# A change to a kernel

A Trainium2 kernel in raw Bass. Each change is traced through the code before it is run; then its result is given, and at the end why.

## The inputs

From the reference program:

~~~python
D_MODEL = 1024
BATCH = 1
SEQ = 1024
DEPTH = 1
M_WIDTH = D_MODEL
M_HEADS = 4
M_HEAD_DIM = M_WIDTH // M_HEADS
M_CHUNK = 128
CONV_WIDTH = 4
A_GROUPS = ((128, 1), (512, 4), (2048, 16))
N_GROUPS = 3
A_HEADS_PER_GROUP = 4
A_HEAD_DIM = 128
A_OUT_WIDTH = A_HEADS_PER_GROUP * A_HEAD_DIM
A_QKV_WIDTH = N_GROUPS * A_OUT_WIDTH
A_BLOCK = 128
ROPE_DIM = A_HEAD_DIM // 4
ROPE_THETA = 500000.0
NORM_EPS = 1e-6
NEG_INF = -1e30
IN_SPLITS = (M_WIDTH, M_WIDTH, M_WIDTH, M_WIDTH, M_WIDTH, 2 * M_HEADS, A_QKV_WIDTH, A_QKV_WIDTH, A_QKV_WIDTH, A_OUT_WIDTH, D_MODEL, D_MODEL)
IN_WIDTH = 5 * M_WIDTH + 2 * M_HEADS + 3 * A_QKV_WIDTH + A_OUT_WIDTH + 2 * D_MODEL
kernel_name = 'hybrid_mlstm_dilated_attn_block'
_drawn_inputs = setup_inputs
def setup_inputs(seed: int = 0) -> dict:
    key = jax.random.key(seed)
    ks = jax.random.split(key, 12)
    f32 = jnp.float32
    nrm = jax.random.normal
    x = nrm(ks[0], (BATCH, SEQ, D_MODEL), f32)
    pre_norm_w = 1.0 + 0.05 * nrm(ks[1], (DEPTH, D_MODEL), f32)
    w_in = nrm(ks[2], (DEPTH, D_MODEL, IN_WIDTH), f32) * D_MODEL ** -0.5
    b_if = jnp.concatenate([0.1 * nrm(ks[3], (DEPTH, M_HEADS), f32), jnp.linspace(3.0, 6.0, M_HEADS, dtype=f32)[None, :] + 0.1 * nrm(ks[4], (DEPTH, M_HEADS), f32)], axis=-1)
    conv_w = nrm(ks[5], (DEPTH, CONV_WIDTH, 2 * M_WIDTH), f32) * CONV_WIDTH ** -0.5
    conv_b = 0.01 * nrm(ks[6], (DEPTH, 2 * M_WIDTH), f32)
    m_norm_w = 1.0 + 0.05 * nrm(ks[7], (DEPTH, M_WIDTH), f32)
    w_proj_m = nrm(ks[8], (DEPTH, M_WIDTH, D_MODEL), f32) * M_WIDTH ** -0.5
    w_proj_a = nrm(ks[9], (DEPTH, A_OUT_WIDTH, D_MODEL), f32) * A_OUT_WIDTH ** -0.5
    w_out = nrm(ks[10], (DEPTH, D_MODEL, D_MODEL), f32) * D_MODEL ** -0.5
    post_norm_w = 1.0 + 0.05 * nrm(ks[11], (DEPTH, D_MODEL), f32)
    return {'x': x, 'pre_norm_w': pre_norm_w, 'w_in': w_in, 'b_if': b_if, 'conv_w': conv_w, 'conv_b': conv_b, 'm_norm_w': m_norm_w, 'w_proj_m': w_proj_m, 'w_proj_a': w_proj_a, 'w_out': w_out, 'post_norm_w': post_norm_w}
def setup_inputs(seed=0):
    import zlib
    import numpy as np
    out = dict(_drawn_inputs(seed))
    spreads = {}
    factors = {'conv_b': 8.0}
    for name, (base, spread) in spreads.items():
        noise = np.random.default_rng([zlib.crc32(name.encode()), seed]).standard_normal(out[name].shape)
        drawn = base * np.exp(spread * noise) if base else spread * noise
        out[name] = jnp.asarray(drawn.astype(out[name].dtype))
    for name, factor in factors.items():
        out[name] = (out[name] * factor).astype(out[name].dtype)
    return out
~~~

## The kernel

This version passes the check below. Parts that the changes do not touch are left out, as marked.

~~~python
from contextlib import ExitStack
import numpy as np
from concourse import mybir
from concourse.alu_op_type import AluOpType as ALU
ACT = mybir.ActivationFunctionType
AX = mybir.AxisListType
F32 = mybir.dt.float32
F32R = mybir.dt.float32r
BF16 = mybir.dt.bfloat16
P = 128
DM = 1024
S = 1024
KT = DM // P
NT = S // P
# ... lines 15 to 21 left out
EPS = 1e-6
NEG = -1.0e30
ASCALE = float(AD) ** -0.5
C_QM, C_KM, C_VM, C_OM, C_ZM = (i * DM for i in range(5))
C_IF = 5 * DM
C_QA = C_IF + 2 * MH
C_KA = C_QA + NG * AOUT
C_VA = C_KA + NG * AOUT
C_ZA = C_VA + NG * AOUT
C_GM = C_ZA + AOUT
C_GA = C_GM + DM
RING = 4
# ... lines 34 to 40 stand in the diff
    "P2": ("A12", "B21", "c"),
    "P6": ("S2", "T2", "a"),
    "P5": ("S1", "T1", "b"),
    "P7": ("S3", "T3", "a"),
    "P4": ("A22", "T4", "a"),
    "P3": ("S4", "B22", "b"),
}
WHOLE = "PA"
BLOCKS = ("B11", "B21", "B22", "T1", "T2", "T3", "T4")
SUMS = ("S1", "S2", "S3", "S4")
HEAD_PAIRS = ((("k", 0), ("v", 0)), (("q", 0), ("v", 1)), (("k", 1), ("q", 1)),
              (("k", 2), ("v", 2)), (("z", 0), ("q", 2)))
# ... lines 53 to 58 left out
FREED = ("B11", "B21", "T2", "T1")
class Tile:
    def __init__(self, kind, head=0, part=0):
        self.kind, self.head, self.part = kind, head, part
# ... lines 63 to 82 left out
def plan_products(first, count):
    seq = [(first, "P1")]
    for p in range(first, first + count):
        seq += [(p, n) for n in ("P2", "P6", "P5") if (p, n) not in seq]
        if p + 1 == first + count:
            seq.append((p, "P7"))
        elif p:
            seq += [(p, "P7"), (p + 1, "P1")]
        else:
            seq += [(1, "P1"), (0, "P7"), (1, "P2")]
        seq += [(p, "P4"), (p, "P3")]
# ... lines 94 to 97 left out
def slot_tiles(i):
    g = SLOT_UNIT[i]
    first = SLOT_UNIT.index(g)
# ... lines 101 to 107 left out
def hybrid_kernel(nc, x, w_in, w_if, w_pm, w_pa, w_out, b_gate, conv_wt, conv_bt, pre_wt, m_wt, post_w,
# ... lines 109 to 112 left out
    NM = len(pairs)
    seq = plan_products(0, NP) + [(t, WHOLE) for t in range(KT)] + plan_products(NP, NM - NP)
    NK = len(seq)
    NY = NM + (NT - YD) // 2
    pairs += [Pair("y", i, Tile("y", 0, YD + 2 * i), Tile("y", 0, YD + 2 * i + 1)) for i in range(NY - NM)]
    seq += plan_products(NM, NY - NM)
    no = {v: i for i, v in enumerate(seq)}
    FIRST_M = next(p for p in range(NP) if pairs[p].kind != "att")
    pair_of = {(q.kind, q.head): p for p, q in enumerate(pairs) if q.kind not in ("att", "y")}
    def att_pair(h, kind, g):
        return 5 * h + next(i for i, two in enumerate(HEAD_PAIRS) if (kind, g) in two)
    NSTEP = NK + 6
    base_of = [7 * p for p in range(NP)] + [no[p, "P2"] - 1 for p in range(NP, NM)]
# ... lines 126 to 128 left out
    for t in range(KT):
        weights_at[no[t, WHOLE] - 4 if t else no[0, WHOLE] - 9].append(("whole", t))
    for p in range(NP, NM):
        weights_at[max(no[KT - 2, WHOLE] - 2 + p - NP, base_of[p] - 10)].append(("pair", p))
    sums_at = {base_of[p] - (3 if p > 1 else 2): p for p in range(1, NM)}
    third_at = {base_of[p] - (2 if p > 1 else 0): p for p in range(1, NM)}
    fourth_at = {base_of[p] + 1: p for p in range(1, NM)}
# ... lines 136 to 156 left out
    for h in range(AH):
        base = 35 * h
        for i, s in enumerate(SLOT_AT):
            items[base + s + 3].append(("pv", h, i))
        for i, s in enumerate(SLOT_AT):
# ... lines 162 to 167 left out
        for i, s in enumerate(SLOT_AT):
# ... lines 169 to 192 left out
    for h, (first, gap) in enumerate(((177, 3.25), (203, 4.375), (238, 4.375), (273, 3.5))):
# ... lines 194 to 208 left out
        kind, at = pairs[p].kind, 7 * p
# ... lines 210 to 241 left out
    W0 = no[0, WHOLE]
# ... lines 243 to 247 left out
    for at, b in ((0, "B11"), (1, "B21"), (3, "T2"), (3, "T1"), (4, "T3"), (5, "T4"), (6, "B22")):
# ... lines 249 to 251 left out
    for at, b, i in ((1, "T1", 0), (1, "T1", 1), (2, "T2", 0), (2, "T2", 1), (2, "T3", 0), (3, "T3", 1),
                     (4, "T4", 0), (4, "T4", 1)):
        dve_late[W0 + at].append(("hm_sum", b, i))
    for at, b, i in ((3, "B11", 0), (3, "B11", 1), (4, "B21", 0), (5, "B21", 1), (5, "T2", 0), (5, "T2", 1),
                     (6, "T1", 0), (6, "T1", 1), (6, "T3", 0), (7, "T3", 1), (7, "T4", 0), (7, "T4", 1),
# ... lines 257 to 262 left out
    for at, b in ((0, "B11"), (0, "T1"), (0, "B22"), (2, "B21")):
        sp_late[W0 + at].append(("hm_in", b))
    for v in range(2 * KT):
        p, o = NP + v // 4, v % 4
        done = base_of[p] + (2, 5, 7, 8)[o]
        if v < 4:
            sp_late[W0 + v + 7].append(("quarter_in", v))
        if v + 4 < 2 * KT:
            sp_late[done + 1].append(("quarter_in", v + 4))
    last = NM - 1
    for i, (b, name) in enumerate(zip(FREED, ("P1", "P2", "P6", "P5"))):
        at = no[last, name] + 1
        sp_late[at].append(("out_in", i))
        for j in range(2):
# ... lines 277 to 283 stand in the diff
    act_late[NK].append(("merged_hi", 0, 1))
    dve_late[NK].append(("merged_lo", 0, 1))
    ring_no, ring_by = {}, {}
    keep_no = {}
    taken = {"dve": 0, "act": 0}
    def fill(key, by):
        ring_no[key] = len(ring_no)
        taken[by] += 1
        ring_by[key] = (by, taken[by])
    for s in range(NSTEP):
        for it in items[s]:
# ... lines 295 to 321 left out
    low_dve = [k in (4, 6, 7) or name in ("P7", "P3") for k, (_, name) in enumerate(seq)]
    low_count = [(mine, low_dve[:k + 1].count(mine)) for k, mine in enumerate(low_dve)]
    conv_no = {v: i for i, v in enumerate(
        (p, j) for p, j in sorted(tmp_no, key=lambda v: tmp_no[v]) if pairs[p].kind != "mz")}
    def tmp_before(p, j):
        uses = sorted(tmp_no, key=lambda v: tmp_no[v])
        before = [i for i, v in enumerate(uses[:tmp_no[p, j]]) if tmp_at[v] == tmp_at[p, j]]
# ... lines 329 to 336 left out
    with ctx:
        def at(name, shape, dt, offset):
            return nc.alloc_sbuf_tensor_at(name, shape, dt, offset=offset)
        A_H = (nc.sbuf_base + 63) // 64 * 64
        BLK = 4 * HALF * 4
        A_W = A_H + 2 * len(BLOCKS) * BLK
        A_P = A_W + 40960
        A_T = A_P + 64000
        A_M = A_T + 4096
        h_hi = {b: at(f"hi_{b}", [P, 4, HALF], F32R, A_H + i * BLK) for i, b in enumerate(BLOCKS)}
        h_lo = {b: at(f"lo_{b}", [P, 4, HALF], F32R, A_H + (len(BLOCKS) + i) * BLK) for i, b in enumerate(BLOCKS)}
        h_sum = {b: at(f"sum_{b}", [P, 4, HALF], F32, A_H + (len(BLOCKS) + i) * BLK)
                 for i, b in enumerate(BLOCKS) if b in ("B22", "T1", "T3", "T4")}
        raw = [at(f"raw{i}", [P, 2, KT, P], F32, A_W + i * 8192) for i in range(2)]
        s1_sb = at("s1_sb", [P, 4, P], F32, A_W + 16384)
        s2_sb = at("s2_sb", [P, 4, P], F32, A_W + 18432)
        w_hi_ring = [at(f"w_hi{i}", [P, 4, P], F32R, A_W + 20480 + i * 4096) for i in range(RING)]
        w_lo_ring = [at(f"w_lo{i}", [P, 4, P], F32R, A_W + 22528 + i * 4096) for i in range(RING)]
        snap = [at(f"snap{i}", [P, HALF], F32, A_W + 36864 + i * 2048) for i in range(2)]
        tw = [at("tw0", [P, 2, 2, KT, P], F32R, A_W), at("tw1", [P, 2, 2, KT, P], F32R, A_W + 20480)]
# ... lines 357 to 368 left out
        A_S = A_P + 39424
        qo_sb = [at(f"qo{i}", [P, S], F32, A_S if i == 0 else A_Q + (i - 1) * 4096) for i in range(4)]
        k_sb = [at(f"k{i}", [P, S], F32, A_S + (4096, 8192, 20480)[i]) for i in range(NG)]
        vr_sb = at("vr_sb", [P, S], F32, A_S + 12288)
        v_sb = [at("v0_sb", [P, S], F32, A_S + 16384), at("v1_sb", [P, S], F32, A_P + 23040)]
        x_sb = at("x_sb", [P, NT, DM], F32, A_Q)
        h_sum["T2"] = at("sum_T2", [P, 4, HALF], F32, A_Q + 8192)
        b_sb = at("b_sb", [P, KT, HALF], F32, A_P)
        iw = at("iw", [P, KT, P], F32R, A_P + 20992)
        diag = at("diag", [P, NT, P], F32, A_H + (len(BLOCKS) + BLOCKS.index("T3")) * BLK)
        x_junk = at("x_junk", [P, DM], F32, A_P + 59904)
# ... lines 380 to 389 left out
        stage = [at(f"stage{i}", [P, 2, S], F32, A_S + i * 8192) for i in range(3)]
# ... lines 391 to 410 left out
        hm_raw = {b: at(f"hm_raw_{b}", [P, 4, HALF], F32, A_H + (len(BLOCKS) + BLOCKS.index(b)) * BLK) for b in BLOCKS}
        merged = at("merged", [P, KT, S], F32, A_P)
        gst = [at(f"gst{i}", [P, S], F32, A_S + 8192 + i * 4096) for i in range(4)]
        pm_sb = at("pm_sb", [P, 2, S], F32, A_S)
        out_hi = [at(f"out_hi{i}", [P, 2, DM], F32R, A_H + BLOCKS.index(b) * BLK) for i, b in enumerate(FREED)]
        out_lo = [at(f"out_lo{i}", [P, 2, DM], F32R, A_H + (len(BLOCKS) + BLOCKS.index(b)) * BLK)
                  for i, b in enumerate(FREED)]
        out_raw = [at(f"out_raw{i}", [P, 2, DM], F32, A_H + (len(BLOCKS) + BLOCKS.index(b)) * BLK)
                   for i, b in enumerate(FREED)]
        merged_at = (A_W, A_W + 8192)
        merged_hi = [at(f"merged_hi{i}", [P, KT, P], F32R, a) for i, a in enumerate(merged_at)]
        merged_lo = [at(f"merged_lo{i}", [P, KT, P], F32R, a + 4096) for i, a in enumerate(merged_at)]
        t_at = {"T1": (A_H + BLOCKS.index("T3") * BLK, A_H + (len(BLOCKS) + BLOCKS.index("T3")) * BLK),
                "T3": (A_H + BLOCKS.index("T4") * BLK, A_H + (len(BLOCKS) + BLOCKS.index("T4")) * BLK),
                "T2": (A_H + BLOCKS.index("B22") * BLK, A_H + (len(BLOCKS) + BLOCKS.index("B22")) * BLK),
                "T4": (A_S + 8192, A_S + 16384)}
        t_less = {b: at(f"t_less_{b}", [P, 4, HALF], F32, t_at[b][0]) for b in ("T1", "T3")}
# ... lines 428 to 434 stand in the diff
        pos[0] = A_M
        ident = small("ident", [P, P], F32)
        tril = small("tril", [P, P], F32)
        mask_sb = small("mask_sb", [P, 3 * P], BF16, 2)
        cols = small("cols", [P, 4, MH, NT], F32)
        decay = small("decay", [P, MH, NT], F32)
        cw = small("cw", [P, 16, 4], F32)
        cb = small("cb", [P, 16], F32)
        prew = small("prew", [P, KT], F32)
        mw = small("mw", [P, KT], F32)
        bg = small("bg", [MH * NT, 2], F32)
# ... lines 446 to 470 left out
        hm_dram = nc.dram_tensor("hm_spill", [DM, S], F32).ap()
# ... lines 472 to 497 left out
        hm_in = {b: sem(f"hm_in_{b}") for b in ("B11", "B21", "T1", "B22")}
# ... lines 499 to 501 left out
        y_out = [sem(f"y_out{i}") for i in range(4)]
# ... lines 503 to 508 left out
        block_in = {b: sem(f"block_in_{b}") for b in ("T1", "T2", "T3", "T4")}
        block_sum, block_hi, block_lo, block_low = (sem(n) for n in ("block_sum", "block_hi", "block_lo", "block_low"))
# ... lines 511 to 544 left out
        att_lo, hm_sum, hm_lo = sem("att_lo"), sem("hm_sum"), sem("hm_lo")
        pa_done, gated, mg_done, mg_lo = sem("pa_done"), sem("gated"), sem("mg_done"), sem("mg_lo")
        w_out_lo = sem("w_out_lo")
        y_read, y_done = sem("y_read"), sem("y_done")
# ... lines 549 to 554 left out
        def sum_wait(eng, p, name):
            i = SUMS.index(name)
            eng.wait_ge(s12_done if i < 2 else s34_done, 2 * p + i % 2 + 1)
        def blocks_of(p):
            if pairs[p].kind == "y":
                first, second = (merged[:, :, q.part * P:(q.part + 1) * P] for q in pairs[p].tiles)
# ... lines 561 to 570 left out
        def block_wait(eng, b):
            eng.wait_ge(block_low if b in ("T1", "T3") else block_lo, 1 if b in ("T1", "T2") else 2)
        def operand(p, name):
            a11, a12, a21, a22 = blocks_of(p)
            return {"A11": a11, "A12": a12, "A22": a22, "S1": s1_sb[:], "S2": s2_sb[:], "S3": a21, "S4": s2_sb[:],
# ... lines 576 to 579 left out
        def low_wait(eng, k):
            by_dve, count = low_count[k]
            eng.wait_ge(lo_dve if by_dve else lo_pool, count)
        def raw_wait(eng, p, j):
            if pairs[p].kind == "y":
                eng.wait_ge(mg_done, 16)
                return
            if p == 0 and j == 0:
                eng.wait_ge(w0_in, 16)
            eng.wait_ge(raw_in[p % 2][j], 16 * (p // 2 + 1 + (KT // 2 if p >= NP else 0)))
        def whole_wait(eng, t):
            for j in range(2):
                eng.wait_ge(raw_in[t % 2][j], 16 * (NP // 2 + t // 2 + 1))
        def copied(eng, kt):
            eng.wait_ge(b_done, COPY_ORDER.index(kt) + 1)
# ... lines 595 to 599 left out
        def stage_left(eng, p):
            i, before = slot_count(p)
            eng.wait_ge(stage_out[i], 16 * (before + 1))
        def place(p, j):
            t = pairs[p].tiles[j]
            if pairs[p].kind == "y":
                return y_sb[t.part][:], 1
# ... lines 607 to 613 left out
                return vr_sb[:], DIL[t.part]
            if t.kind == "q":
                return qo_sb[(NG * t.head + t.part) % 4][:], DIL[t.part]
            return z_sb[:], 1
        def half_view(tile, d, half):
            n = HALF // d
            return tile.rearrange("p (r u) -> p r u", r=d)[:, :, half * n:(half + 1) * n]
        def token_view(tile, d):
            return tile.rearrange("p (u r) -> p r u", r=d)
        def place_wait(eng, p, j):
            t = pairs[p].tiles[j]
# ... lines 625 to 630 stand in the diff
                else:
                    eng.wait_ge(mg_done, 4 * (p - NP))
            elif pairs[p].kind != "att":
                i, before = slot_count(p)
                if before:
                    eng.wait_ge(stage_out[i], 16 * before)
                elif i == 0:
                    eng.wait_ge(comb, NG * (AH - 1))
                    eng.wait_ge(pe_ring, ring_no["scores", AH - 1, 3] + 1)
                elif i == 1:
                    eng.wait_ge(pe_ring, ring_no["scores", AH - 1, 7] + 1)
                else:
                    eng.wait_ge(pe_keep, keep_no["pv", AH - 1, 7] + 1)
                    eng.wait_ge(pe_ring, ring_no["scores", AH - 1, 9] + 1)
            elif t.kind == "k":
                if h:
                    eng.wait_ge(pe_ring, ring_no["scores", h - 1, (3, 7, 9)[g]] + 1)
            elif t.kind == "v":
                if h or g:
                    hp, gp = (h, g - 1) if g else (h - 1, NG - 1)
                    eng.wait_ge(pe_ring, ring_no["vT", hp, gp, 1] + 1)
            elif t.kind == "q":
                i = NG * h + g - 4
                if i >= 0:
                    eng.wait_ge(comb, i + 1)
                else:
                    if g == 2:
                        eng.wait_ge(if_out, 64)
            elif t.kind == "z":
                if h:
                    eng.wait_ge(att_out, 16 * h)
                else:
                    eng.wait_ge(g_out, 16)
                    eng.wait_ge(pe_ring, ring_no["cols",] + 1)
        def ring_taken(eng, key):
            by, count = ring_by[key]
            eng.wait_ge(ring_dve if by == "dve" else ring_act, count)
        def prob_part(h, i):
            return prob[:, (NSLOT * h + i) % 2, :]
        def hm_slot(h, n):
            return hm_sb[:, (NT * h + n) % HM_SLOTS, :]
        def two_tiles(t, i):
            return t[:, 2 * i:2 * i + 2, :]
        def pa_slot(t):
            return (side, side, proj, proj, proj, proj, side, side)[t][:, t % 2, :]
# ... lines 676 to 682 stand in the diff
                if t.kind in ("k", "q", "v"):
                    return {"q": C_QA, "k": C_KA, "v": C_VA}[t.kind] + t.part * AOUT + t.head * AD
                if t.kind == "z":
                    return C_ZA + t.head * AD
                if t.kind == "pm":
                    return t.part * P
                if t.kind == "gate":
                    return (C_GA + t.part * P) if t.part < KT else (C_GM + (t.part - KT) * P)
                first = {"mq": C_QM, "mk": C_KM, "mv": C_VM, "mo": C_OM, "mz": C_ZM}[t.kind]
                return first + t.head * MD + t.part * P
            def weights(p, j):
# ... lines 694 to 699 left out
            def whole_weights(t):
                if t < 2:
                    low_wait(sp, no[NP - 2 + t, "P4"])
                    low_wait(sp, no[NP - 2 + t, "P3"])
                else:
                    low_wait(sp, no[t - 2, WHOLE])
# ... lines 706 to 709 left out
            def next_weights(what, i):
# ... lines 711 to 713 left out
                if i in (NP, NP + 1):
                    low_wait(sp, no[KT - 2 + i - NP, WHOLE])
                else:
                    low_wait(sp, no[i - 2, "P4"])
                    low_wait(sp, no[i - 2, "P3"])
                weights(i, 0)
                weights(i, 1)
            def tail_piece(it):
# ... lines 722 to 727 left out
                elif what == "hm_in":
                    b = it[1]
                    rows, cols_ = {"B11": (0, 0), "T1": (0, 1), "B21": (1, 0), "B22": (1, 1)}[b]
                    name = {"B11": "P1", "B21": "P2", "T1": "P5", "B22": "P3"}[b]
                    sp.wait_ge(pe_prod, no[NP - 1, name] + 1)
# ... lines 733 to 749 left out
                elif what == "quarter_in":
# ... lines 751 to 759 left out
                    for c, src in enumerate((KT + t, t)):
                        sp.dma_start(gst[v % 4][:, half_of(c)], gate_dram[src][:, half_of(half)]).then_inc(gst_in[v % 4], 16)
                elif what == "out_in":
                    i = it[1]
                    sp.wait_ge(pe_prod, no[NM - 1, ("P1", "P2", "P6", "P5")[i]] + 1)
                    sp.dma_start(out_raw[i][:], w_out[2 * i * P:(2 * i + 2) * P, :].rearrange("(k p) c -> p k c", p=P)
                                 ).then_inc(out_in[i], 16)
                elif what == "block_in":
# ... lines 768 to 770 left out
                    if b == "T4":
                        sp.wait_ge(mg_done, 16)
                    else:
                        sp.wait_ge(pe_prod, no[NM - 1, {"T1": "P7", "T3": "P4", "T2": "P3"}[b]] + 1)
                    first, less = {"T1": (w[0, 1], w[0, 0]), "T3": (w[0, 1], w[1, 1]), "T2": (w[1, 1], None),
                                   "T4": (w[1, 0], None)}[b]
# ... lines 777 to 779 left out
                elif what == "post_in":
                    sp.wait_ge(pe_prod, no[KT - 1, WHOLE] + 1)
                    sp.dma_start(pw_sb[:], post_w.partition_broadcast(P)).then_inc(pw_in, 16)
            def piece(it):
# ... lines 784 to 806 left out
                elif what == "rope_in":
# ... lines 808 to 811 left out
                    for j, kind in enumerate("kq"):
# ... lines 813 to 822 left out
                elif what == "rope_out":
# ... lines 824 to 826 left out
                    for j, into in enumerate((k_sb[g], qo_sb[r % 4])):
# ... lines 828 to 868 left out
                elif what == "spill":
# ... lines 870 to 876 left out
                    first = 2 * ("mq", "mk", "mv", "mo").index(kind)
# ... lines 878 to 928 left out
            for dst, src in ((bg, b_gate), (cw, conv_wt), (cb, conv_bt), (mw, m_wt), (tril, c_tril),
                             (mask_sb, c_mask)):
                into = dst[:].bitcast(mybir.dt.uint16) if dst is mask_sb else dst[:]
                sp.dma_start(into, src).then_inc(const_in, 16)
            sp.wait_ge(h_sum_done, 16)
            sp.wait_ge(h_ready["B11"], 4)
            sp.wait_ge(h_ready["B21"], 4)
            for r in range(2):
                rope_table(r)
            for k in range(NSTEP):
                for what, i in weights_at[k]:
                    next_weights(what, i)
# ... lines 941 to 953 stand in the diff
                if i < NT - 1:
                    sp.dma_start(out[t * P:(t + 1) * P, :], y_sb[t][:]).then_inc(y_out[t % 4], 16)
                else:
                    for half in range(2):
# ... lines 958 to 965 stand in the diff
        def _(g):
            TT = nc.gpsimd.tensor_tensor
            def add(p, name):
                a11, _, a21, a22 = blocks_of(p)
                if name == "S1":
                    raw_wait(g, p, 1)
                    if p:
                        low_wait(g, no[p - 1, "P5" if p > 1 else "P3"])
                    ins = TT(s1_sb[:], a21, a22, ALU.add)
                else:
                    raw_wait(g, p, 0)
                    sum_wait(g, p, "S1")
                    if p:
                        low_wait(g, no[p - 1, "P3"])
                    ins = TT(s2_sb[:], s1_sb[:], a11, ALU.subtract)
                ins.then_inc(s12_done, 1)
# ... lines 982 to 1014 left out
            for j in range(2):
                g.wait_ge(h_hi_done, j + 1)
                g.wait_ge(h_sum_done, 2 * j + 2)
                h_low("T2", j)
            low(3)
            for k in range(NSTEP):
                if k and k + LEAD < NK and not low_dve[k + LEAD]:
                    low(k + LEAD)
                if k in sums_at:
                    add(sums_at[k], "S1")
                    add(sums_at[k], "S2")
                for it in pool_late[k]:
                    what = it[0]
                    if what == "norm":
                        h = it[1]
                        g.wait_ge(mean_sq, MS_M + h + 1)
                        TT(mrs[:], msq[:, h % 2], halfneg[:], ALU.pow).then_inc(root, 1)
            def y_root(i):
                t = i if i < YD else i + 1 - 2 * ((i - YD) % 2)
# ... lines 1034 to 1040 stand in the diff
            def y_parts(p):
                add(p, "S1")
                add(p, "S2")
            y_parts(NM)
            for k in range(NK, NK + LEAD + 1):
                if not low_dve[k]:
                    low(k)
            y_root(0)
            block_low_part("T1")
            y_root(1)
            block_low_part("T3")
            for i in range(2, YD):
                y_root(i)
            for k in range(NK, len(seq)):
# ... lines 1055 to 1064 stand in the diff
        def _(pe):
            def work(key):
                i = ring_no[key]
                if i >= BANKS:
                    ring_taken(pe, ring_key[i - BANKS])
                elif i == 0:
                    copied(pe, 2)
                else:
                    pe.wait_ge(h_sum_done, 6 + i)
                return bank[i % BANKS]
            def whole_tile(t, wh, wl):
# ... lines 1076 to 1126 left out
            def product(k):
# ... lines 1128 to 1134 left out
                if p >= NM and b in t_hi:
# ... lines 1136 to 1142 left out
                elif name == "P5" and p:
# ... lines 1144 to 1146 left out
                elif name == "P7":
                    pe.wait_ge(u2_done, p + 1)
                elif name == "P4":
                    pe.wait_ge(u3_done, p + 1)
                elif name == "P3":
                    pe.wait_ge(c22_done, p + 1)
                first = name in ("P1", "P2", "P5")
                for kt in range(4):
                    if p == 0 and b == "T2" and kt >= 2:
# ... lines 1156 to 1161 left out
                    for i, (w, m) in enumerate(((wh, mh), (wh, ml_), (wl, mh))):
# ... lines 1163 to 1165 left out
            def gate_tokens(half):
# ... lines 1167 to 1170 left out
                else:
                    parts = [(kt, name) for name, o in (("B11", 0), ("T1", 0), ("B22", 4)) for kt in range(o, o + 4)]
                for i, (kt, name) in enumerate(parts):
# ... lines 1174 to 1193 left out
            def weigh(h, i):
# ... lines 1195 to 1199 left out
                for j, (n, m, at_) in enumerate(tiles):
# ... lines 1201 to 1214 left out
            def gate_columns():
                pe.wait_ge(rows_ready, 1)
                b = work(("cols",))
                for a, r in enumerate((r_b, r_t, r_dec, r_m)):
# ... lines 1219 to 1284 left out
            def second_half(kt):
                i = HT2_ORDER.index(kt)
# ... lines 1287 to 1302 left out
            for k in range(NSTEP):
# ... lines 1304 to 1327 left out
                if k < NK:
# ... lines 1329 to 1331 left out
            for t in range(YD):
                output_tile(t)
            for k in range(NK, len(seq)):
                product(k)
        @block.scalar
        def _(act):
# ... lines 1338 to 1357 left out
            def after(k):
                p, name = seq[k]
                if name not in ("P1", "P6", "P7", "P4"):
# ... lines 1361 to 1371 left out
                elif name == "P7":
# ... lines 1373 to 1378 left out
            def merged_high(t, part):
# ... lines 1380 to 1385 left out
                if t < 2:
                    low_wait(act, no[NM - 2 + t, "P4"])
                    low_wait(act, no[NM - 2 + t, "P3"])
                else:
                    act.wait_ge(pe_y, 2 * t - 2)
                A(merged_hi[t % 2][:, rows_, :], merged[:, rows_, t * P:(t + 1) * P], ACT.Copy, scale=0.5).then_inc(mg_hi, 1)
            def y_squares(t, half):
# ... lines 1393 to 1395 left out
                A(y_junk[:], y_slot(t)[:, half_of(half)], ACT.Square, scale=DM ** -0.5,
                  accum_out=ysq[:, t, half:half + 1]).then_inc(row_sq, 1)
            def pair_squares(k):
                p, name = seq[k]
                j, half, done = {"P2": (0, 0, c11_done), "P7": (1, 1, c22_done), "P4": (1, 0, c21_done),
                                 "P3": (0, 1, c12_done)}[name]
                t = pairs[p].tiles[j].part
                act.wait_ge(done, p + 1)
                squares[0] += 1
                act.wait_ge(row_sq, SQ_Y + squares[0] - 1)
                A(y_junk[:], y_sb[t][:, half_of(half)], ACT.Square, scale=0.5 * DM ** -0.5,
# ... lines 1407 to 1413 stand in the diff
                if t:
                    act.wait_ge(row_sq, t)
                A(tmp[0][:], x_sb[:, t, :], ACT.Square, scale=DM ** -0.5, accum_out=ssq[:, t:t + 1]).then_inc(row_sq, 1)
            def first_high(kt):
                b, j = ("B11", kt) if kt < 4 else ("B21", kt - 4)
                act.wait_ge(pe_ht, kt + 1)
                A(h_hi[b][:, j, :], ht1_bank[kt], ACT.Copy, scale=prew[:, kt:kt + 1]).then_inc(b1_hi, 1)
            def first_copy(kt):
                b, j = ("B11", kt) if kt < 4 else ("B21", kt - 4)
                act.wait_ge(h_ready[b], j + 1)
                A(b_sb[:, kt, :], ht1_bank[kt], ACT.Copy, scale=prew[:, kt:kt + 1]).then_inc(b_done, 1)
# ... lines 1425 to 1456 left out
            h_high("T2", 0, 2)
            high(3)
            h_high("T2", 1, 4)
            second_half(2)
            h_high("T2", 2, 6)
            second_half(3)
            h_high("T2", 3, 8)
            for j in range(4):
                h_high("T1", j, 2 * j + 1)
# ... lines 1466 to 1471 left out
            for j in range(4):
                h_high("T3", j, 9 + j)
            high(7)
            after(5)
            for j in range(4):
                h_high("T4", j, 13 + j)
            high(8)
            ACT_EARLY, HIGH_EARLY = (2, 5), 8
            def piece(it):
# ... lines 1481 to 1560 left out
                    h, part = it[1:]
                    act.wait_ge(m_fac, h + 1)
                    for n in range(4 * part, 4 * part + 4):
                        ins = A(hm_slot(h, n), hm_slot(h, n), ACT.Copy, scale=mfac[:, n:n + 1])
                    ins.then_inc(m_norm, 1)
                elif what == "att_hi":
                    i = it[1]
                    act.wait_ge(att_in, 16)
                    A(two_tiles(at_hi, i), two_tiles(at_raw, i), ACT.Copy).then_inc(att_hi, 1)
                elif what == "hm_hi":
                    b, i = it[1:]
# ... lines 1572 to 1578 stand in the diff
                    act.wait_ge(out_in[i], 16)
                    A(out_hi[i][:, j, :], out_raw[i][:, j, :], ACT.Copy).then_inc(w_out_hi, 1)
                elif what == "merged_hi":
                    merged_high(*it[1:])
            for k in range(NSTEP):
                if 1 < k <= NK and k - 1 not in ACT_EARLY:
                    after(k - 1)
                for it in items[k]:
                    what = it[0]
                    if what == "pv":
                        h, i = it[1:]
# ... lines 1590 to 1639 left out
                if HIGH_EARLY < k + LEAD < NK:
                    high(k + LEAD)
                for it in items[k]:
                    if it[0] == "scores":
                        h, i = it[1:]
                        g, tiles, _ = slot_tiles(i)
                        ring_taken(act, it)
                        for j, (n, m, at_) in enumerate(tiles):
                            v = prob_part(h, i)[:, at_ * P:(at_ + m) * P]
                            ins = A(v, v, ACT.Exp, bias=ml[:, h % 2, g, n, 0:1], scale=-1.0,
                                    accum_out=ml[:, h % 2, g, n, 1:2])
                        ins.then_inc(p_exp, 1)
                for it in act_late[k]:
                    piece(it)
            for part in range(2):
# ... lines 1655 to 1666 stand in the diff
                after(k)
                if k + LEAD > NK + LEAD and k + LEAD < len(seq):
                    high(k + LEAD)
                if name in ("P2", "P7", "P4", "P3"):
                    pair_squares(k)
        @block.vector
        def _(dve):
            steps = [0]
            def step(ins):
                ins.then_inc(v_step, 1)
                steps[0] += 1
# ... lines 1678 to 1680 left out
            def quarter(v):
# ... lines 1682 to 1686 left out
                if v == 0:
                    dve.wait_ge(pe_prod, no[KT - 1, WHOLE] + 1)
                STT(mine, two[:, half_of(0)], 1.0, mine, ALU.add, ALU.mult).then_inc(gated, 1)
                dve.wait_ge(gated, v + 1)
                TT(merged[:, t, half_of(half)], mine, two[:, half_of(1)], ALU.add).then_inc(mg_done, 1)
            def after(k):
                p, name = seq[k]
                if name == "P2":
# ... lines 1695 to 1700 left out
                    if NP <= p < NM:
                        dve.wait_ge(c11_done, p + 1)
                        quarter(4 * (p - NP))
                elif name == "P7":
# ... lines 1705 to 1709 left out
                    if NP <= p < NM:
                        dve.wait_ge(c22_done, p + 1)
                        quarter(4 * (p - NP) + 1)
                elif name == "P4" and NP <= p < NM:
# ... lines 1714 to 1719 left out
                elif name == "P3":
# ... lines 1721 to 1725 left out
                    if NP <= p < NM:
                        dve.wait_ge(c12_done, p + 1)
                        quarter(4 * (p - NP) + 3)
            def rope(h, g):
# ... lines 1730 to 1733 left out
                step(V.stream_shuffle(rope_y[:].rearrange("p a b -> p (a b)"), rope_x[:].rearrange("p a b -> p (a b)"),
                                      list(range(16, 32)) + list(range(16))))
# ... lines 1736 to 1774 left out
            def add(p, name):
                a11, a12, a21, _ = blocks_of(p)
                if name == "S3":
                    sum_wait(dve, p, "S1")
                    raw_wait(dve, p, 0)
                    ins = TT(a21, a21, a11, ALU.subtract)
                else:
                    low_wait(dve, no[p, "P6"])
                    ins = TT(s2_sb[:], a12, s2_sb[:], ALU.subtract)
                ins.then_inc(s34_done, 1)
# ... lines 1785 to 1790 left out
            def merged_low(t, part):
                merged_parts.append((t, part))
                dve.wait_ge(mg_hi, len(merged_parts))
                rows_ = slice(0, KT) if t >= 2 else slice(6, KT) if part else slice(0, 6)
                STT(merged_lo[t % 2][:, rows_, :], merged[:, rows_, t * P:(t + 1) * P], 0.5,
                    merged_hi[t % 2][:, rows_, :].bitcast(F32), ALU.mult, ALU.subtract).then_inc(mg_lo, 1)
            def tail_piece(it):
# ... lines 1798 to 1803 left out
                elif what == "hm_sum":
                    b, i = it[1:]
                    part = {c: two_tiles(hm_raw[c], i) for c in BLOCKS}
                    if b == "T1":
                        dve.wait_ge(hm_in["T1"], 16)
                        dve.wait_ge(hm_in["B11"], 16)
                        ins = TT(part["T1"], part["T1"], part["B11"], ALU.subtract)
                    elif b == "T2":
                        dve.wait_ge(hm_in["B22"], 16)
                        dve.wait_ge(hm_sum, i + 1)
                        dve.wait_ge(pe_prod, no[NP - 1, "P6"] + 1)
                        ins = TT(part["T2"], part["B22"], part["T1"], ALU.subtract)
                    elif b == "T3":
                        dve.wait_ge(hm_sum, 2 + i + 1)
                        dve.wait_ge(pe_prod, no[NP - 1, "P7"] + 1)
                        ins = TT(part["T3"], part["B11"], part["T2"], ALU.subtract)
                    else:
                        dve.wait_ge(hm_in["B21"], 16)
                        dve.wait_ge(pe_prod, no[NP - 1, "P4"] + 1)
                        ins = TT(part["T4"], part["B21"], part["T2"], ALU.subtract)
                    ins.then_inc(hm_sum, 1)
                elif what == "hm_lo":
                    b, i = it[1:]
                    dve.wait_ge(hm_hi, hm_hi_no[b, i])
                    dve.wait_ge(hm_sum, 6 + i + 1 if b in ("B21", "T2") else 4 + i + 1)
                    TT(two_tiles(h_lo[b], i), two_tiles(hm_raw[b], i), two_tiles(h_hi[b], i).bitcast(F32), ALU.subtract
                       ).then_inc(hm_lo, 1)
                elif what == "merged_lo":
                    merged_low(*it[1:])
# ... lines 1833 to 1925 left out
            def late_square(t):
# ... lines 1927 to 1929 left out
                V.tensor_tensor_reduce(out=x_junk[:], in0=x_sb[:, t, :], in1=x_sb[:, t, :], scale=1.0 / DM, scalar=EPS,
# ... lines 1931 to 1939 left out
            def second_half(j):
                dve.wait_ge(pe_ht, KT + 2 * j + 1)
                copied(dve, j)
                STT(h_sum["T1"][:, j, :], ht2_bank[j], prew[:, j:j + 1], b_sb[:, j, :], ALU.mult, ALU.subtract
# ... lines 1944 to 1946 left out
                STT(h_sum["T2"][:, j, :], ht2_bank[4 + j], prew[:, 4 + j:5 + j], h_sum["T1"][:, j, :],
                    ALU.mult, ALU.subtract).then_inc(h_sum_done, 1)
            def third_sum(j):
                dve.wait_ge(h_sum_done, 2 * j + 2)
                TT(h_sum["T3"][:, j, :], b_sb[:, j, :], h_sum["T2"][:, j, :], ALU.subtract).then_inc(h_sum_done, 1)
            def fourth_sum(j):
                copied(dve, 4 + j)
                dve.wait_ge(h_sum_done, 2 * j + 2)
                TT(h_sum["T4"][:, j, :], b_sb[:, 4 + j, :], h_sum["T2"][:, j, :], ALU.subtract
# ... lines 1956 to 1981 left out
            for j in (2, 3):
                h_low("T2", j, j + 1, h_ready_late)
            add(0, "S3")
            for j in range(4):
                h_low("T1", j, 4 + j + 1, h_ready["T1"])
# ... lines 1987 to 1995 left out
            sums_and_low("T3", third_sum, 12)
            low(6)
            low(7)
            sums_and_low("T4", fourth_sum, 16)
# ... lines 2000 to 2082 left out
            for k in range(NSTEP):
                if k and k <= NK and k - 1 not in DVE_EARLY:
                    after(k - 1)
                if k in third_at:
                    add(third_at[k], "S3")
# ... lines 2088 to 2101 left out
                if 8 < k + LEAD < NK and low_dve[k + LEAD]:
# ... lines 2103 to 2105 left out
            def result(t):
                for half in range(2):
                    columns = half_of(half)
                    dve.wait_ge(row_sq, SQ_Y + 2 * t + half + 1)
                    if half:
                        STT(ysum[:, t:t + 1], ysq[:, t, 0:1], EPS, ysq[:, t, 1:2], ALU.add, ALU.add).then_inc(mean_sq, 1)
                    elif t == 0:
                        dve.wait_ge(pw_in, 16)
                        dve.wait_ge(mg_done, 16)
                    elif t >= 2:
                        dve.wait_ge(y_out[t % 4 - 2], 16)
                    TT(y_sb[t][:, columns], y_slot(t)[:, columns], pw_sb[:, columns], ALU.mult).then_inc(y_read, 1)
                dve.wait_ge(y_read, 2 * t + 2)
                dve.wait_ge(root, ROOT_Y + t + 1)
                dve.wait_ge(x_in[t], 32)
                with_x(t, slice(0, KT))
            def with_x(t, part):
                rows_ = y_sb[t][:].rearrange("p (k c) -> p k c", c=P)[:, part, :]
                STT(rows_, rows_, yrs[:, t:t + 1], x_slot(t)[:, part, :], ALU.mult, ALU.add).then_inc(y_done, 1)
            def pair_result(p, j, at_):
                t = pairs[p].tiles[j].part
                last = at_ == NT - 1
                first, second = (0, 3) if j == 0 else (1, 2)
                dve.wait_ge(row_sq, SQ_Y + 2 * YD + 4 * (p - NM) + second + 1)
                STT(ysum[:, t:t + 1], ysq[:, t, 0:1], EPS, ysq[:, t, 1:2], ALU.add, ALU.add).then_inc(mean_sq, 1)
                columns = half_of(1) if j == 0 else slice(0, DM)
                step(STT(y_sb[t][:, columns], y_sb[t][:, columns], 0.5, pw_sb[:, columns], ALU.mult, ALU.mult))
                dve.wait_ge(root, ROOT_Y + at_ + 1)
                dve.wait_ge(x_in[t], 32)
                for part in (slice(0, 4), slice(4, 8)) if last else (slice(0, KT),):
                    with_x(t, part)
            def block_sums(b):
                dve.wait_ge(block_in[b], 32 if b in t_less else 16)
                if b in ("T2", "T4"):
                    dve.wait_ge(block_sum, 1 if b == "T2" else 2)
                if b == "T4":
                    ins = TT(t_sum[b][:], t_sum[b][:], t_sum["T2"][:], ALU.subtract)
                elif b == "T2":
                    ins = TT(t_sum[b][:], t_sum[b][:], t_sum["T1"][:], ALU.subtract)
                else:
# ... lines 2146 to 2168 stand in the diff
                p, name = seq[k]
# ... lines 2170 to 2177 stand in the diff
                    early = y_sb[pairs[p].tiles[0].part][:, half_of(0)]
                    STT(early, early, 0.5, pw_sb[:, half_of(0)], ALU.mult, ALU.mult)
                elif name == "P3":
                    pair_result(p, 0, YD + 2 * (p - NM) + 1)
def constants():
    i = np.arange(P)
    query, key = i[:, None], i[None, :]
    residue = S // DIL[2]
    seen = np.concatenate([key >= query, key <= query,
                           (key <= query) & (key // residue == query // residue)], axis=1)
    mask = np.where(seen, 0.0, NEG).astype(np.float32)
# ... lines 2189 to 2195 left out
    for g, d in enumerate(DIL):
        at = np.arange(S)
        token = at % (S // d) * d + at // (S // d)
        for i, t in enumerate((cos, sin)):
            rope[g, :, :, i] = t[:, token].reshape(32, 4, 2 * P).transpose(1, 0, 2)
    rope = rope.reshape(NG, P, 2, 2 * P)
    return np.eye(P, dtype=np.float32), (mask.view(np.uint32) >> 16).astype(np.uint16), tril, rope
def kernel(x, pre_norm_w, w_in, b_if, conv_w, conv_b, m_norm_w, w_proj_m, w_proj_a, w_out, post_norm_w):
# ... lines 2204 to 2227 left out
    args.append(nc.dram_tensor("out", (S, DM), F32, kind="ExternalOutput").ap())
    hybrid_kernel(nc, *args)
    r = run_bass_kernel_spmd(nc, [arrays], core_ids=[0])
    return r.results[0]["out"].reshape(1, S, DM)
~~~

## The check

Each version is built for the chip and then run in the instruction-level simulator with its race detector on. The run must end, and the outputs must be finite and agree with the reference within bounds. A version can fail by a data race, a semaphore race, a deadlock, NaN or inf, wrong values, a read of memory that it has not written, or a refusal by the build. The simulator fills memory that was never written with NaN and refuses most reads of bytes that still belong to an earlier tile.

## Change 1, to the kernel above

~~~diff
--- before.py
+++ after.py
@@ -34,7 +34,7 @@
 LEAD = RING - 1
 BANKS = 3
 HM_SLOTS = 12
-YD = 4
+YD = 2
 VE = MD + 2
 PRODUCTS = {
     "P1": ("A11", "B11", "a"),
@@ -277,7 +277,7 @@
             act_late[min(at + 4, NK)].append(("out_hi", i, j))
             dve_late[(at + 4, NK - 1, NK, NK)[i]].append(("out_lo", i, j))
     sp_late[NK - 1].append(("post_in",))
-    for i, (b, at) in enumerate((("T1", no[last, "P7"] + 1), ("T3", no[last, "P4"] + 1), ("T2", NK), ("T4", NK + 1))):
+    for b, at in (("T1", no[last, "P7"] + 1), ("T2", NK), ("T4", NK), ("T3", NK + 1)):
         sp_late[at].append(("block_in", b))
     act_late[NK - 2].append(("merged_hi", 0, 0))
     dve_late[NK - 2].append(("merged_lo", 0, 0))
@@ -428,7 +428,7 @@
         t_sum = {b: at(f"t_sum_{b}", [P, 4, HALF], F32, v[1]) for b, v in t_at.items()}
         t_hi = {b: at(f"t_hi_{b}", [P, 4, HALF], F32R, v[0]) for b, v in t_at.items()}
         t_lo = {b: at(f"t_lo_{b}", [P, 4, HALF], F32R, v[1]) for b, v in t_at.items()}
-        y_sb = [at(f"y_sb{i}", [P, DM], F32, A_S + i % 2 * 4096 if i < YD else A_W + (i - YD) * 4096) for i in range(NT)]
+        y_sb = [at(f"y_sb{i}", [P, DM], F32, A_S + i % 2 * 4096 if i < YD else A_W + (i - YD) % 4 * 4096) for i in range(NT)]
         y_junk = at("y_junk", [P, HALF], F32, A_T)
         pw_sb = at("pw_sb", [P, DM], F32, A_P + 32768)
         tmp = [at("tmp0", [P, S], F32, A_T), at("tmp1", [P, S], F32, A_P + 12800)]
@@ -625,6 +625,8 @@
             h, g = t.head, t.part
             if pairs[p].kind == "y":
                 eng.wait_ge(pe_y, 2 * YD)
+                if t.part >= YD + 4:
+                    eng.wait_ge(y_out[t.part % 4], 16)
             elif pairs[p].kind == "pm":
                 if p == NP:
                     stage_left(eng, NP - 1)
@@ -676,7 +678,7 @@
         def y_slot(t):
             return side[:, t % 2, :]
         def x_slot(t):
-            return merged[:, :, t % 4 * P:(t % 4 + 1) * P]
+            return merged[:, :, t % YD * P:(t % YD + 1) * P]
         @block.sync
         def _(sp):
             def column(t):
@@ -941,13 +943,13 @@
                 for it in sp_late[k]:
                     piece(it)
             def x_again(t):
-                if t < 4:
+                if t < YD:
                     sp.wait_ge(mg_lo, 2 * t + 2 if t < 2 else t + 3)
                 else:
-                    sp.wait_ge(y_done, t - 3)
+                    sp.wait_ge(y_done, t - YD + 1)
                 sp.dma_start(x_slot(t), x[t * P:(t + 1) * P, :].rearrange("p (k c) -> p k c", c=P)).then_inc(x_in[t], 16)
             order = list(range(YD)) + [t for i in range(YD, NT, 2) for t in (i + 1, i)]
-            for t in range(4):
+            for t in range(YD):
                 x_again(t)
             for i, t in enumerate(order):
                 sp.wait_ge(y_done, i + 1)
@@ -958,8 +960,8 @@
                         sp.wait_ge(y_done, NT + half)
                         sp.dma_start(out[t * P:(t + 1) * P, half_of(half)], y_sb[t][:, half_of(half)]
                                      ).then_inc(y_out[t % 4], 16)
-                if i + 4 < NT:
-                    x_again(i + 4)
+                if i + YD < NT:
+                    x_again(i + YD)
             for i in range(4):
                 sp.wait_ge(y_out[i], 48 if i == order[-1] % 4 else 32)
         @block.gpsimd
@@ -1034,7 +1036,7 @@
                 g.wait_ge(mean_sq, MS_Y + i + 1)
                 TT(yrs[:, t:t + 1], ysum[:, t:t + 1], halfneg[:, 0:1], ALU.pow).then_inc(root, 1)
             def block_low_part(b):
-                g.wait_ge(block_hi, ("T1", "T2", "T3", "T4").index(b) + 1)
+                g.wait_ge(block_hi, ("T1", "T2", "T4", "T3").index(b) + 1)
                 if b == "T1":
                     g.wait_ge(block_sum, 2)
                 TT(t_lo[b][:], t_sum[b][:], t_hi[b][:].bitcast(F32), ALU.subtract).then_inc(block_low, 1)
@@ -1055,10 +1057,10 @@
                 if NK + LEAD < k + LEAD < len(seq) and not low_dve[k + LEAD]:
                     low(k + LEAD)
                 p, name = seq[k]
-                if (p, name) == (NM, "P5"):
-                    y_parts(NM + 1)
+                if name == "P5" and p < NY - 1:
+                    y_parts(p + 1)
                 if name in ("P4", "P3") and p < NY - 1:
-                    y_root(YD + (name == "P3"))
+                    y_root(YD + 2 * (p - NM) + (name == "P3"))
             for i in range(NT - 2, NT):
                 y_root(i)
         @block.tensor
@@ -1407,7 +1409,7 @@
                   accum_out=ysq[:, t, half:half + 1]).then_inc(row_sq, 1)
             squares = [2 * YD]
             def block_high(b):
-                act.wait_ge(block_sum, ("T1", "T2", "T3", "T4").index(b) + 1)
+                act.wait_ge(block_sum, ("T1", "T2", "T4", "T3").index(b) + 1)
                 A(t_hi[b][:], t_sum[b][:], ACT.Copy).then_inc(block_hi, 1)
             def square(t):
                 act.wait_ge(x_in[t], 16)
@@ -1572,7 +1574,7 @@
                     if b in ("B11", "B21", "B22"):
                         act.wait_ge(hm_in[b], 16)
                     else:
-                        act.wait_ge(hm_sum, 2 * ("T1", "T2", "T3", "T4").index(b) + i + 1)
+                        act.wait_ge(hm_sum, 2 * ("T1", "T2", "T4", "T3").index(b) + i + 1)
                     A(two_tiles(h_hi[b], i), two_tiles(hm_raw[b], i), ACT.Copy).then_inc(hm_hi, 1)
                 elif what == "out_hi":
                     i, j = it[1:]
@@ -1655,12 +1657,13 @@
                 merged_high(1, part)
             for k in range(NK, NK + LEAD + 1):
                 high(k)
+            HIGHS = (("T1", "T2", "T4"), ("T3",))
             for t in range(YD):
                 y_squares(t, 0)
                 y_squares(t, 1)
                 if t + 2 < YD:
                     merged_high(t + 2, 0)
-                for b in (("T1",), ("T2",), ("T3", "T4"), ())[t]:
+                for b in HIGHS[t]:
                     block_high(b)
             for k in range(NK, len(seq)):
                 p, name = seq[k]
@@ -2146,23 +2149,18 @@
                     ins = TT(t_sum[b][:], t_sum[b][:], t_less[b][:], ALU.subtract)
                 ins.then_inc(block_sum, 1)
             def block_low_part(b):
-                dve.wait_ge(block_hi, ("T1", "T2", "T3", "T4").index(b) + 1)
+                dve.wait_ge(block_hi, ("T1", "T2", "T4", "T3").index(b) + 1)
                 TT(t_lo[b][:], t_sum[b][:], t_hi[b][:].bitcast(F32), ALU.subtract).then_inc(block_lo, 1)
             for part in range(2):
                 merged_low(1, part)
             add(NM, "S3")
             result(0)
-            merged_low(2, 0)
             block_sums("T1")
             block_sums("T2")
-            result(1)
-            merged_low(3, 0)
-            block_sums("T3")
             block_sums("T4")
             block_low_part("T2")
-            result(2)
-            block_low_part("T4")
-            result(3)
+            block_sums("T3")
+            result(1)
             for k in range(NK, len(seq)):
                 if NK + LEAD < k + LEAD < len(seq) and low_dve[k + LEAD]:
                     low(k + LEAD)
@@ -2170,8 +2168,10 @@
                 after(k)
                 if name == "P6":
                     add(p, "S4")
-                if (p, name) == (NM, "P7"):
-                    add(NM + 1, "S3")
+                if name == "P7" and p < NY - 1:
+                    add(p + 1, "S3")
+                if k == NK + 1:
+                    block_low_part("T4")
                 if name == "P4":
                     pair_result(p, 1, YD + 2 * (p - NM))
                     dve.wait_ge(row_sq, SQ_Y + 2 * YD + 4 * (p - NM) + 1)
~~~

### Trace

**Step 1. The hunks in order.**
1. `YD` goes from 4 to 2. This changes `NY`, the "y" pairs, `seq`, `SQ_Y` uses, `y_sb` and the waits on `pe_y`.
2. SP loads of the blocks are reordered to T1, T2, T4, T3.
3. `y_sb` tiles from `YD` on wrap modulo 4 in `A_W`.
4. `place_wait` gains a wait on `y_out` for `t.part >= YD + 4`.
5. `x_slot` has `YD` = 2 slots instead of 4, in `merged`.
6. `x_again` thresholds and prefetch distance use `YD`.
7. `block_hi` and `block_sum` indices (Pool, ACT, DVE) follow T1, T2, T4, T3.
8. Pool `y_parts` and `y_root` are generalised to three pairs.
9. ACT `hm_hi` uses the new order for `hm_sum`.
10. `HIGHS` replaces the per-tile list of high parts.
11. The DVE tail loses `merged_low(2,0)`, `merged_low(3,0)`, `result(2)` and `result(3)`, and its block sums move.
12. DVE `add(p + 1, "S3")` is issued for each pair, and `block_low_part("T4")` moves to `k == NK + 1`.

**Step 2. Pairs and sequence.** `NY = NM + 3`, with tile pairs (2,3), (4,5), (6,7). `plan_products(NM, 3)` gives P1 P2 P6 P5 P7 P1' P4 P3, then P2 P6 P5 P7 P1'' P4 P3, then P2 P6 P5 P7 P4 P3: 21 products. Every (p, name) appears once, so `no` is well formed.

**Step 3. Does the `hm_sum` change let ACT read T4 too early?** DVE still appends sums in the order T1, T2, T3, T4, so T3 completes counts 5 and 6, and T4 completes 7 and 8. ACT now waits 7 and 8 for T3, and only 5 and 6 for T4. The schedule list `(4, "T3"), (5, "T4")` places T3 first, if the left-out loop body queues `hm_hi` from it. ACT is a strict FIFO, and its wait for 8 then precedes the T4 reads, so T4 is covered by accident. Does the longer T3 wait hang? The T4 sums sit in `dve_late[W0 + 4]`, ahead of that step's `hm_lo`. The printed `hm_lo` at `W0 + 3` are B11, whose high is at `W0 + 1`. No cycle shows in the printed lines; some neighbouring pieces are left out.

**Step 4. Residual blocks in the tail.** DVE runs T1 (`block_sum` 1), T2 (2, waits 1), T4 (3, waits 2), `block_low_part("T2")`, then T3 (4). ACT waits 1, 2, 3 for T1, T2, T4 after the squares of tile 0, then 4 for T3. `block_hi` becomes 1, 2, 3, 4 in the same order. DVE waits `block_hi` 2 for T2, which ACT supplies before tile 1's squares. Pool waits 1 for T1 and 4 for T3. T2's low part, which overwrites `t_sum["T2"]`, is issued after T4's sum, which reads it, on the same queue. `block_lo` reaches 1 with T2 and 2 with T4, matching `block_wait`. The chain closes without a cycle.

**Step 5. Is T4's low part late enough to deadlock PE?** T4 serves P4, the seventh y product. DVE issues it at `k == NK + 1`, needing `block_hi` 3, which ACT gives before its own y loop. PE can go on through P1, P2, P6, P5 and P7 meanwhile.

**Step 6. `y_sb` wrap.** Offsets from `A_W` are: tile 2 at 0, 3 at 4096, 4 at 8192, 5 at 12288, 6 at 0, 7 at 4096. `merged_hi` and `merged_lo` fill the same 16384 bytes, and `pe_y >= 4` covers both output tiles. Tile 6 waits `y_out[2] >= 16`, which only tile 2's store can have met by then; tile 7 waits `y_out[3]` for tile 3. Final counts: `order[-1]` is 6, so `y_out[2]` reaches 16 + 32 = 48 and the others 32. Which writers call `place_wait` is left out.

**Step 7. First x slots.** `x_slot(0)` is `merged` columns 0 to 127 and `x_slot(1)` is 128 to 255. `x_again(0)` waits `mg_lo` 2, `x_again(1)` waits 4; the four remaining low parts give those counts. The operands for tiles 2 to 7 lie from column 256 on, so these loads leave them alone.

**Step 8. Do later x loads reach a slot after its reader?** The rule is `sp.wait_ge(y_done, t - YD + 1)`, and slots go by `t % 2`. `order` is [0, 1, 3, 2, 5, 4, 7, 6]. DVE increments `y_done` in that order: `result(0)` gives 1, `result(1)` gives 2, then P4 calls `pair_result(p, 1, ...)` for tile 3 (3), and P3 calls `pair_result(p, 0, ...)` for tile 2 (4).
- i = 0: `x_again(2)` waits 1 and replaces x[0], already used.
- i = 1: `x_again(3)` waits 2 and replaces x[1], already used.
- i = 2: SP stores tile 3, then `x_again(4)` waits `4 - 2 + 1 = 3` and writes slot 0.

Slot 0 then holds x[2]. Its reader is tile 2's `with_x`, the fourth `y_done`. A count of 3 shows only that tile 3 has finished.

**Step 9. Does anything else order that pair?** Tile 2's read is preceded by waits on `row_sq`, `root` and `x_in[2]` at 32. None depends on the DMA of x[4], which raises `x_in[4]`. On the SP side the DMA follows `y_done >= 3` and the store of tile 3, and neither implies tile 2's read. The DMA page of the Trainium skill says the ordering an author has is the completion semaphore; no semaphore links these two. The DMA write of `merged[:, :, 0:128]` and the DVE read of the same bytes are unordered.

**Step 10. Does it repeat?** `x_again(5)` waits 4 and replaces x[3], used at 3, so it is ordered. `x_again(6)` waits 5, which is tile 5's count, yet replaces x[4], read at 6: the same fault again. `x_again(7)` waits 6 and is ordered. With the old four slots, the replaced tiles were 0 to 3, finished in natural order, so the formula held there.

**Step 11. Remaining places.** `y_root` in Pool maps i = 2, 3, 4, 5 to tiles 3, 2, 5, 4, and the closing loop covers 6 and 7, matching `ROOT_Y + at_ + 1`. Pool's S2 for the next pair waits for the low part of P3, made by DVE shortly after; no cycle shows.

**Step 12. Weighing.** The fault of steps 8 to 10 is present on every schedule, since no wait orders the overwrite of x[2] against its read. Wrong values in tiles 2 and 4 would follow if the DMA lands first, but the race detector should meet the unordered pair first. No earlier hang or build refusal appears in the printed lines. A data race on the x slots in `merged` is expected.

Verdict before the run: it fails with a data race (chance of passing: 4 in 100).

### Result

The version failed with a data race.

~~~text
RaceCondition: Single-core race (core 0)
READ(merged_149) without proper synchronization with prior op WRITE(merged_149) that updates x_in4 to 32, but this READ only waited on x_in4 >= 16. The prior op is SDMA packets on HWDGE queue of SP (qSPDynamicHW) engines 0,1,2,3,4,5,6,7,8,9,10,11,12,13,14,15 (#561 on engine 0).
Prior Instruction I-1248 :  SP DMACopy wait:S[y_done]>=3 out=[dt.float32@merged_149_set:[[8192, 128], [1024, 8], [1, 128]]] in=[dt.float32@x_in_set+524288:[[128, 1024], [1, 1], [1, 128]]] queue=qSPDynamicHW mode=Copy oob_is_err=True cce_op=AluOpType.bypass single_packet=False ant_dge_precooked=False  update:S[x_in4]+=16
Current Instruction I-15928 : DVE TensorScalarPtr wait:S[x_in2]>=32 out=[dt.float32@y_sb2_187_set:[[1024, 128], [1, 1024]]] in=[dt.float32@y_sb2_187_set:[[1024, 128], [1, 1024]], dt.float32@yrs_216_set+2:[[8, 128], [1, 1]], dt.float32@merged_149_set:[[8192, 128], [1024, 8], [1, 128]]] op0=AluOpType.mult reverse0=False op1=AluOpType.add reverse1=False apply_transpose=False is_tensor_scalar_addr=False is_scalar_tensor_tensor=True is_tensor_tensor_scan=False negate_second_output=False  update:S[y_done]++1
~~~

## Trying a fix

Step 8 found this fault: I-1248 is the SP load of x[4], issued on y_done>=3 and raising x_in4 to 32, and I-15928 is tile 2's read of the same merged slot. Step 10's x_again(6) repeats it. The wait must count the replaced tile's place in order.

~~~diff
--- before.py
+++ after.py
@@ -947,5 +947,5 @@
                     sp.wait_ge(mg_lo, 2 * t + 2 if t < 2 else t + 3)
                 else:
-                    sp.wait_ge(y_done, t - YD + 1)
+                    sp.wait_ge(y_done, order.index(t - YD) + 1)
                 sp.dma_start(x_slot(t), x[t * P:(t + 1) * P, :].rearrange("p (k c) -> p k c", c=P)).then_inc(x_in[t], 16)
             order = list(range(YD)) + [t for i in range(YD, NT, 2) for t in (i + 1, i)]
~~~

Loads of x[2] to x[7] now wait for y_done 1, 2, 4, 3, 6 and 5, each the count of the read being replaced. No cycle appears: count 4 needs x[2], loaded at i = 0, and count 6 needs x[4], loaded at i = 2. The risk is a fault in the second and third y pairs, especially a left-out writer of the wrapped y_sb tiles without its place_wait. A pass is still more likely than not. Chance of passing: 73 in 100.

The patched version passed the check.

The pass confirms that the count taken from `order` closes the race the run named, and that no other fault the check can see was hidden behind it; the patched version was not run on a chip. The patch cures the fault. It gives up only loading x[4] and x[6] while tiles 2 and 4 may still read those slots. The slots could instead be assigned and loaded by place in `order`.

## Why change 1 failed

The rule is that a reload must wait for a completion count that includes the reader of the tile it replaces. It follows from `x_slot` reusing a slot every `YD` tiles while `y_done` counts tiles in the sequence of `order`.

In the kernel before the change, four slots meant that loads 4 to 7 replaced tiles 0 to 3. Those finish in natural order, so `t - 3` was exact.

A chip could be harmed: the code lets the load overwrite x[2] before it is added, and the Trainium skill's DMA page offers only semaphores for ordering.

The trace in hindsight. The verdict before the run was right. Step 8 decided it, and step 9 rightly found no other order between the load and the read.

Step 3 leaned on left-out queueing of `hm_hi`, and step 6 left open which writers call `place_wait`. The patched version keeps both pieces of code and passes, which settles those doubts for the simulator only. It also bears out steps 4, 5 and 11, which expected no cycle.

Step 10's second race, x[6] over x[4], was never printed by a run, because the first race ended it. The patch mends that wait with the same line, and no run tested it alone.

To carry over. When a change shrinks a ring of slots whose reuse is gated by a completion count, list the order in which the readers finish and check that each reload's count includes the reader of the tile it replaces; a count taken from the tile number is enough only if the replaced tile's reader is among the readers it counts, as x[3] is for `x_again(5)` and x[2] is not for `x_again(4)`.
